# A change to a kernel

A Trainium2 kernel in Tile. Each change is traced through the code before it is run; then its result is given, and at the end why.

## The inputs

From the reference program:

~~~python
D_MODEL = 2048
BATCH = 1
SEQ = 256
DEPTH = 2
HEAD_DIM = 128
N_HEADS = D_MODEL // HEAD_DIM
BRANCH_WIDTH = N_HEADS * HEAD_DIM
DSWA_PATTERNS = ((128, 1), (512, 4), (2048, 16))
N_GROUPS = 3
DSWA_QBLOCK = 128
MOBA_BLOCK = 256
MOBA_TOPK = 3
MOBA_QCHUNK = 16
N_MIXERS = 2
N_A = (DEPTH + 1) // 2
N_B = DEPTH // 2
A_IN_WIDTH = (3 * N_GROUPS + 1) * BRANCH_WIDTH
B_IN_WIDTH = 4 * BRANCH_WIDTH
EPS = 1e-6
NEG = -1e30
kernel_name = "hybrid_dilated_moba_adaln_trunk"
_drawn_inputs = setup_inputs
def setup_inputs(seed: int = 0) -> dict:
    key = jax.random.key(seed)
    ks = jax.random.split(key, 10)
    f32 = jnp.float32
    x = jax.random.normal(ks[0], (BATCH, SEQ, D_MODEL), f32)
    c = jax.random.normal(ks[1], (BATCH, D_MODEL), f32)
    norm_w = 1.0 + 0.02 * jax.random.normal(ks[2], (DEPTH, D_MODEL), f32)
    mod_w = jax.random.normal(ks[3], (DEPTH, D_MODEL, 3 * D_MODEL), f32) * (0.5 * D_MODEL ** -0.5)
    mod_b = 0.02 * jax.random.normal(ks[4], (DEPTH, 3 * D_MODEL), f32)
    a_w_in = jax.random.normal(ks[5], (N_A, D_MODEL, A_IN_WIDTH), f32) * D_MODEL ** -0.5
    a_w_out = jax.random.normal(ks[6], (N_A, BRANCH_WIDTH, D_MODEL), f32) * BRANCH_WIDTH ** -0.5
    b_w_in = jax.random.normal(ks[7], (N_B, D_MODEL, B_IN_WIDTH), f32) * D_MODEL ** -0.5
    b_w_out = jax.random.normal(ks[8], (N_B, BRANCH_WIDTH, D_MODEL), f32) * BRANCH_WIDTH ** -0.5
    final_norm_w = 1.0 + 0.02 * jax.random.normal(ks[9], (D_MODEL,), f32)
    return {"x": x, "c": c, "norm_w": norm_w, "mod_w": mod_w, "mod_b": mod_b,
            "a_w_in": a_w_in, "a_w_out": a_w_out, "b_w_in": b_w_in, "b_w_out": b_w_out,
            "final_norm_w": final_norm_w}
def setup_inputs(seed=0):
    import zlib
    import numpy as np
    out = dict(_drawn_inputs(seed))
    spreads = {}
    factors = {'norm_w': 8.0, 'mod_b': 4.903, 'final_norm_w': 2.791}
    for name, (base, spread) in spreads.items():
        noise = np.random.default_rng([zlib.crc32(name.encode()), seed]).standard_normal(out[name].shape)
        drawn = base * np.exp(spread * noise) if base else spread * noise
        out[name] = __import__('jax').numpy.asarray(drawn.astype(out[name].dtype))
    for name, factor in factors.items():
        out[name] = (out[name] * factor).astype(out[name].dtype)
    return out
~~~

## The kernel

This version passes the check below.

~~~python
import math
from contextlib import ExitStack
import numpy as np
import concourse.bass as bass
import concourse.tile as tile
from concourse import mybir
from concourse.masks import make_identity
from concourse._compat import with_exitstack
F32 = mybir.dt.float32
F32R = mybir.dt.float32r
AF = mybir.ActivationFunctionType
ALU = mybir.AluOpType
AX = mybir.AxisListType
P = 128
S = 256
D = 2048
KC = D // P
H = 16
DH = 128
EPS = 1e-6
SCALE = DH ** -0.5
GC = 512
NB = 4
SLOPES = [2.0 ** (-8.0 * (i + 1) / H) for i in range(H)]
MASKED = -1.0e33
def distance_masks():
    m = np.arange(P)
    def block(tq, tk, rule):
        d = tq[:, None] - tk[None, :]
        return np.where(rule(d), -d.astype(np.float32), np.float32(MASKED)).astype(np.float32)
    near = lambda d: (d >= 0) & (d <= 128)
    every = lambda n: (lambda d: (d >= 0) & (d % n == 0))
    even, odd, low, high = 2 * m, 2 * m + 1, m, m + P
    cols = [block(even, even, near), block(even, odd, near), block(even, even, every(4)), block(even, even, every(16)),
            block(odd, even, near), block(odd, odd, near)]
    cols += [block(q, k, lambda d: d >= 0) for q, k in ((low, low), (high, low), (high, high))]
    return np.ascontiguousarray(np.concatenate(cols, axis=1))
@with_exitstack
def trunk_kernel(ctx: ExitStack, tc: tile.TileContext, x, c, norm_w, mod_w, mod_b, a_w_in, a_w_out,
                 b_w_in, b_w_out, final_norm_w, dmask, out):
    nc = tc.nc
    pool = lambda name, bufs, **k: ctx.enter_context(tc.tile_pool(name=name, bufs=bufs, **k))
    const = pool("const", 1)
    hpool = pool("hpool", 1)
    ypool = pool("ypool", 1)
    rawp = pool("rawp", 5)
    wp = pool("wp", NB)
    tp = pool("tp", 3)
    ptp = pool("ptp", 2)
    tmpp = pool("tmpp", 1)
    maccp = pool("maccp", 2)
    small = pool("small", 4)
    actp = pool("actp", 1)
    PS = bass.MemoryType.PSUM
    ps_acc = pool("ps_acc", 4, space=PS)
    ps_s = pool("ps_s", 1, space=PS)
    ps_t = pool("ps_t", 1, space=PS)
    ps_o = pool("ps_o", 1, space=PS)
    ps_y = pool("ps_y", 1, space=PS)
    ctx.enter_context(tc.manual_schedule())
    x_v = x[0].rearrange("(m a) d -> m a d", a=2)
    x_h = x[0].rearrange("(a p) d -> p a d", a=2)
    out_h = out[0].rearrange("(a p) d -> p a d", a=2)
    xnT = [ypool.tile([P, 8, S], F32, name=f"xnT{i}", tag=f"y{i}") for i in range(2)]
    xin = [ypool.tile([P, D], F32, name=f"xin{i}", tag=f"y{2 + i}") for i in range(2)]
    rows = tp.tile([P, 512], F32, name="t")
    rows_c, rows_n, rows_b, cs = rows[:KC, 0:P], rows[:2 * KC, P:2 * P], rows[:96, 2 * P:3 * P], rows[:KC, 3 * P:]
    nc.scalar.dma_start(rows_c, c.rearrange("o (k p) -> (o k) p", p=P))
    nc.scalar.dma_start(rows_n, norm_w.rearrange("l (k p) -> (l k) p", p=P))
    nc.scalar.dma_start(rows_b, mod_b.rearrange("l (k p) -> (l k) p", p=P))
    gate = const.tile([P, D], F32, name="gate")
    dm = const.tile([P, 9 * P], F32, name="dm")
    ident = const.tile([P, P], F32, name="ident")
    make_identity(nc, ident)
    ones = const.tile([P, P], F32, name="ones")
    nc.gpsimd.memset(ones, 1.0)
    ones_r = const.tile([P, P], F32R, name="ones_r")
    nc.vector.tensor_copy(ones_r, ones)
    nhalf = const.tile([P, 2], F32, name="nhalf")
    nc.gpsimd.memset(nhalf, -0.5)
    ccT = const.tile([P, KC], F32, name="ccT")
    nwT = const.tile([P, 2 * KC], F32, name="nwT")
    mbT = const.tile([P, 96], F32, name="mbT")
    abB = const.tile([P, 2 * KC], F32, name="abB")
    ssp = const.tile([P, 8], F32, name="ssp")
    nc.scalar.activation(cs, rows_c, AF.Silu)
    pst = ps_t.tile([P, 512], F32, name="pst", tag="t")
    nc.tensor.transpose(pst[:, 0:KC], cs, ident[:KC, :KC])
    nc.vector.tensor_copy(ccT, pst[:, 0:KC])
    def start_rows():
        psn = ps_y.tile([P, 512], F32, name="psy", tag="y")
        nc.tensor.transpose(psn[:, 16:48], rows_n, ident[:32, :32])
        nc.tensor.transpose(psn[:, 48:144], rows_b, ident[:96, :96])
        nc.vector.tensor_copy(nwT, psn[:, 16:48])
        nc.vector.tensor_copy(mbT, psn[:, 48:144])
        for l in range(2):
            m1 = mbT[:, 48 * l + 16:48 * l + 32]
            nc.vector.tensor_scalar(m1, m1, 1.0, None, op0=ALU.add)
    slots = {}
    def slot(i, name, dtype=F32):
        if i < 12:
            return actp.tile([P, 1024], dtype, name=name, tag=f"a{i}")
        y = 2 + (i - 12) // 2
        if i % 2 == 0:
            slots[y] = ypool.tile([P, 2048], F32, name=f"ext{y}", tag=f"y{y}")
        return slots[y][:, (i % 2) * 1024:(i % 2 + 1) * 1024]
    def mac(acc, raw, kc, first):
        if first:
            nc.vector.tensor_scalar(acc, raw, ccT[:, kc:kc + 1], None, op0=ALU.mult)
        else:
            nc.vector.scalar_tensor_tensor(acc, raw, ccT[:, kc:kc + 1], acc, op0=ALU.mult, op1=ALU.add)
    STRIPS = [1, 2, 2, 2, 1]
    strip_acc = {}
    start_ps = ps_t.tile([P, 512], F32, name="pst", tag="t")
    start_acc = maccp.tile([P, 1024], F32, name="macc", tag="macc")
    def start_unit(u):
        part, i = 1 - u // 4, u % 4
        raw = rawp.tile([P, 4, 256], F32, name="raw", tag="raw")
        src = mod_w[0, i * 512:(i + 1) * 512, part * D:part * D + 256]
        nc.sync.dma_start(raw, src.rearrange("(c p) n -> p c n", p=P))
        for k in range(4):
            kc = 4 * i + k
            if u < 4 or 4 <= kc < 14:
                mac(start_acc[:, part * 256:(part + 1) * 256], raw[:, k], kc, (u, k) in ((0, 0), (5, 0)))
                continue
            for b in range(2):
                nc.tensor.matmul(start_ps[:, b:b + 1], raw[:, k, b * P:(b + 1) * P], ccT[:, kc:kc + 1],
                                 start=u == 4 and k == 0 and b == 0, stop=False, skip_group_check=True)
    def start_sums(ns):
        for n in ns:
            nc.tensor.matmul(start_ps[:, n:n + 1], start_acc[:, n * P:(n + 1) * P], ones[:, 0:1], start=False,
                             stop=True, skip_group_check=True)
    def strip_unit(s, u):
        w = 256 * STRIPS[s]
        n = 1024 // w
        part, i = divmod(u, KC // n)
        if u == 0:
            strip_acc[s] = maccp.tile([P, 1024], F32, name="macc", tag="macc")
        raw = rawp.tile([P, n, w], F32, name="raw", tag="raw")
        n0 = part * D + sum(STRIPS[:s]) * 256
        nc.sync.dma_start(raw, mod_w[0, i * n * P:(i + 1) * n * P, n0:n0 + w].rearrange("(c p) n -> p c n", p=P))
        for k in range(n):
            mac(strip_acc[s][:, part * w:(part + 1) * w], raw[:, k], i * n + k, i == 0 and k == 0)
    piece_acc = {}
    gate_parts = {}
    def piece_unit(layer, part, half, kc):
        key = (layer, part, half)
        if kc == 0:
            piece_acc[key] = maccp.tile([P, 1024], F32, name="macc", tag="macc")
        raw = rawp.tile([P, 1024], F32, name="raw", tag="raw")
        n0 = part * D + half * 1024
        nc.sync.dma_start(raw, mod_w[layer, kc * P:(kc + 1) * P, n0:n0 + 1024])
        mac(piece_acc[key], raw, kc, kc == 0)
    def column_sums(sums, acc, g, pool, tag):
        pc = pool.tile([P, 512], F32, name="pcs", tag=tag)
        for b in range(4):
            nc.tensor.transpose(pc[:, b * P:(b + 1) * P], acc[:, (4 * g + b) * P:(4 * g + b + 1) * P], ident)
        nc.vector.tensor_reduce(sums[:, 4 * g:4 * g + 4], pc.rearrange("p (b k) -> p b k", b=4), axis=AX.X, op=ALU.add)
    def gate_end(layer, half, n):
        acc = piece_acc[layer, 2, half][:, n * 512:(n + 1) * 512]
        hi, lo = (tp.tile([P, 512], F32R, name="t") for _ in range(2))
        nc.scalar.activation(hi, acc, AF.Copy)
        nc.vector.tensor_tensor(lo, acc, hi.bitcast(F32), op=ALU.subtract)
        gate_parts[n] = (hi, lo)
    def gate_add(half, n):
        pg = ps_y.tile([P, 512], F32, name="psy", tag="y")
        for i in range(2):
            nc.tensor.matmul(pg, ones_r, gate_parts[n][i], start=i == 0, stop=i == 1)
        g = gate[:, half * 1024 + n * 512:half * 1024 + (n + 1) * 512]
        nc.vector.tensor_tensor(g, g, pg, op=ALU.add)
    def piece_end(layer, part, half, n):
        sums = small.tile([P, 8], F32, name="sums")
        column_sums(sums, piece_acc[layer, part, half], n, ps_y, "y")
        k = half * 8 + n * 4
        dst = abB[:, part * 16 + k:part * 16 + k + 4]
        m = 48 + part * 16 + k
        nc.vector.tensor_tensor(dst, sums[:, 4 * n:4 * n + 4], mbT[:, m:m + 4], op=ALU.add)
        if part == 1:
            nc.vector.tensor_tensor(dst, dst, nwT[:, 16 + k:20 + k], op=ALU.mult)
    def add_piece(i0, i1, layer, part, half):
        for kc in range(KC):
            at(i0 + kc * (i1 - i0) // KC, piece_unit, layer, part, half, kc)
        if part == 2:
            for n in range(2):
                at(i1 + 3 + 3 * n, gate_end, layer, half, n)
                at(i1 + 5 + 3 * n, gate_add, half, n)
        else:
            for n in range(2):
                at(i1 + 4 + 2 * n, piece_end, layer, part, half, n)
    def load_gate(layer):
        row = mod_b[layer:layer + 1, 2 * D:3 * D]
        (nc.gpsimd if layer else nc.sync).dma_start(gate, row.to_broadcast([P, D]))
    def rstd_of(ss, n):
        r = small.tile([P, 2], F32, name="rstd")
        nc.gpsimd.tensor_scalar(r[:, :n], ss, 1.0 / D, EPS, op0=ALU.mult, op1=ALU.add)
        nc.gpsimd.tensor_tensor(r[:, :n], r[:, :n], nhalf[:, :n], op=ALU.pow)
        return r
    def split(dst, src):
        hi = dst[:, :, 0]
        nc.scalar.activation(hi, src, AF.Copy)
        nc.vector.tensor_tensor(dst[:, :, 1], src, hi.bitcast(F32), op=ALU.subtract)
    start_r = []
    def start_rstd(tt):
        nc.sync.dma_start(xin[tt], x_v[:, tt])
        ss = small.tile([P, 2], F32, name="ss0")
        sq = tmpp.tile([P, 1024], F32, name="sq", tag="tmp")
        for i in range(2):
            nc.scalar.activation(sq, xin[tt][:, i * 1024:(i + 1) * 1024], AF.Square, accum_out=ss[:, i:i + 1])
        st = small.tile([P, 1], F32, name="ss1")
        nc.gpsimd.tensor_tensor(st, ss[:, 0:1], ss[:, 1:2], op=ALU.add)
        start_r.append(rstd_of(st, 1))
    def start_scale(g, tt):
        xc = xin[tt][:, g * 512:(g + 1) * 512]
        if g:
            nc.vector.tensor_scalar(xc, xc, start_r[tt][:, 0:1], None, op0=ALU.mult)
        else:
            nc.scalar.activation(xc, xc, AF.Copy, scale=start_r[tt][:, 0:1])
    def start_transpose(g, tt):
        pt = (ps_s, ps_o)[tt].tile([P, 512], F32, name="pxt", tag="so"[tt])
        for b in range(4):
            k = 4 * g + b
            nc.tensor.transpose(pt[:, b * P:(b + 1) * P], xin[tt][:, k * P:(k + 1) * P], ident)
        nc.scalar.activation(xnT[g // 2][:, 4 * (g % 2):4 * (g % 2) + 4, tt * P:(tt + 1) * P],
                             pt.rearrange("p (k t) -> p k t", k=4), AF.Copy)
    hA = hpool.tile([P, KC, 2, S], F32R, name="hA", tag="h")
    def strip_end(s):
        n = 2 * STRIPS[s]
        k0 = 2 * sum(STRIPS[:s])
        if s:
            pc = small.tile([P, 8], F32, name="sums")
            for g in range(n // 2):
                column_sums(pc, strip_acc[s], g, *((ps_y, "y"), (ps_t, "t"))[g])
        else:
            pc = start_ps
        ab = small.tile([P, 8], F32, name="ab")
        nc.vector.tensor_tensor(ab[:, 4:4 + n], pc[:, n:2 * n], mbT[:, 16 + k0:16 + k0 + n], op=ALU.add)
        nc.vector.tensor_tensor(ab[:, 4:4 + n], ab[:, 4:4 + n], nwT[:, k0:k0 + n], op=ALU.mult)
        nc.vector.tensor_tensor(ab[:, 0:n], pc[:, 0:n], mbT[:, k0:k0 + n], op=ALU.add)
        hf = tmpp.tile([P, 4, S], F32, name="hf", tag="tmp")
        for b in range(n):
            k = k0 + b
            src = xnT[k // 8][:, k % 8]
            nc.scalar.activation(hA[:, k, 0], src, AF.Identity, scale=ab[:, 4 + b:5 + b], bias=ab[:, b:b + 1])
            nc.vector.tensor_scalar(hf[:, b], src, ab[:, 4 + b:5 + b], ab[:, b:b + 1], op0=ALU.mult, op1=ALU.add)
            nc.vector.tensor_tensor(hA[:, k, 1], hf[:, b], hA[:, k, 0].bitcast(F32), op=ALU.subtract)
            if s == 0 and b == 0:
                finish_converts(True)
    def moving(ps, st, kcs, w, tts, first, last):
        wh, wl = w
        for tt in tts:
            for i, kc in enumerate(kcs):
                o = ps[tt]
                hi, lo = (st(kc)[:, n, tt * P:(tt + 1) * P] for n in range(2))
                f, l = first and i == 0, last and i == len(kcs) - 1
                nc.tensor.matmul(o, hi, wh[:, i], start=f, stop=False, skip_group_check=True)
                nc.tensor.matmul(o, hi, wl[:, i], start=False, stop=False, skip_group_check=True)
                nc.tensor.matmul(o, lo, wh[:, i], start=False, stop=l, skip_group_check=True)
    def stationary(ps, st, kcs, w, first, last):
        wh, wl = w
        for h in range(4):
            o = ps[h // 2][:, h % 2 * S:(h % 2 + 1) * S]
            for i, kc in enumerate(kcs):
                f, l = first and i == 0 and h % 2 == 0, last and i == len(kcs) - 1
                hi, lo = st(kc)[:, 0, :], st(kc)[:, 1, :]
                wc = slice(h * P, (h + 1) * P)
                nc.tensor.matmul(o, wh[:, i, wc], hi, start=f, stop=False, skip_group_check=True)
                nc.tensor.matmul(o, wh[:, i, wc], lo, start=False, stop=False, skip_group_check=True)
                nc.tensor.matmul(o, wl[:, i, wc], hi, start=False, stop=l, skip_group_check=True)
    units, steps, tasks, first_tasks, conv = [], [], {}, {}, {}
    def add_unit(w, u, n0, hold=None, after=-1):
        src = w[u * 256:(u + 1) * 256, n0:n0 + GC].rearrange("(c p) n -> p c n", p=P)
        units.append({"src": src, "hold": hold, "after": after, "first": None, "last": None})
        return len(units) - 1
    def add_step(n, pe):
        i = len(steps)
        steps.append((n, pe))
        if units[n]["first"] is None:
            units[n]["first"] = i
        units[n]["last"] = i
        return i
    def at(i, f, *a):
        tasks.setdefault(i, []).append((f, a))
    def at_once(i, f, *a):
        first_tasks.setdefault(i, []).append((f, a))
    to_finish = []
    def convert(n):
        raw = rawp.tile([P, 2, GC], F32, name="raw", tag="raw")
        nc.sync.dma_start(raw, units[n]["src"])
        if units[n]["hold"] is None:
            wh = wp.tile([P, 2, GC], F32R, name="wh")
            wl = wp.tile([P, 2, GC], F32R, name="wl")
        else:
            wh, wl = (slot(i, "held", F32R).rearrange("p (c n) -> p c n", c=2) for i in units[n]["hold"])
        nc.scalar.activation(wh, raw, AF.Copy)
        to_finish.append((raw, wh, wl))
        conv[n] = (wh, wl)
    def finish_converts(halves=False):
        for raw, wh, wl in to_finish:
            for c in [slice(0, 1), slice(1, 2)] if halves else [slice(0, 2)]:
                nc.vector.tensor_tensor(wl[:, c], raw[:, c], wh[:, c].bitcast(F32), op=ALU.subtract)
        to_finish.clear()
    def plan_conversions():
        ring, held, e, plan = [], {}, -1, {}
        for n, u in enumerate(units):
            if u["hold"] is None:
                free = max(u["after"], units[ring[-NB]]["last"] if len(ring) >= NB else -1)
                ring.append(n)
            else:
                free = max(u["after"], held.get(u["hold"][0], -1))
                held[u["hold"][0]] = u["last"]
            e = max(e, free, u["first"] - 8)
            plan.setdefault(e, []).append(n)
        return plan
    groups = {}
    def group_ps(key):
        if key not in groups:
            groups[key] = [ps_acc.tile([P, GC], F32, name="acc", tag="acc") for _ in range(2)]
        return groups[key]
    act = {}
    ys = {}
    def act_of(l, j, p):
        if (l, j, p) not in act:
            act[l, j, p] = slot(slot_of(l, j, p), f"act{l}{j}{p}")
        return act[l, j, p]
    def heads_of(l, j, p):
        return act[l, j, p].rearrange("p (h t) -> p h t", h=4)
    def tokens_of(l, j, p, hh):
        return act[l, j, p].rearrange("p (a n) -> p a n", a=2)[:, :, hh * P:(hh + 1) * P]
    def y_of(l, j):
        if (l, j) not in ys:
            ys[l, j] = ypool.tile([P, 4, 2, S], F32R, name=f"y{l}{j}", tag=f"y{j}")
        return ys[l, j]
    def bias_exp(ps, dmc, slope, parts, t):
        n, w = len(parts), parts[-1].stop
        l, m, nm = (small.tile([P, 2], F32, name=i, bufs=8 if i == "l" else None) for i in ("l", "m", "nm"))
        nc.vector.scalar_tensor_tensor(t[:, :w], dmc, slope / SCALE, ps[:, :w], op0=ALU.mult, op1=ALU.add)
        for i, c in enumerate(parts):
            nc.vector.tensor_reduce(m[:, i:i + 1], t[:, c], axis=AX.X, op=ALU.max)
        nc.vector.tensor_scalar(nm[:, :n], m[:, :n], -SCALE, None, op0=ALU.mult)
        for i, c in enumerate(parts):
            nc.scalar.activation(t[:, c], t[:, c], AF.Exp, bias=nm[:, i:i + 1], scale=SCALE, accum_out=l[:, i:i + 1])
        return l
    def normalize(t, l, parts):
        n = len(parts)
        rl = small.tile([P, 2], F32, name="rl")
        nc.vector.reciprocal(rl[:, :n], l[:, :n])
        for i, c in enumerate(parts):
            nc.vector.tensor_scalar(t[:, c], t[:, c], rl[:, i:i + 1], None, op0=ALU.mult)
    def transpose_p(t, n):
        pt = ps_t.tile([P, 512], F32, name="pst", tag="t")
        for b in range(n):
            nc.tensor.transpose(pt[:, b * P:(b + 1) * P], t[:, b * P:(b + 1) * P], ident)
        pT = ptp.tile([P, 4, P], F32, name="pT")
        nc.scalar.activation(pT[:, :n], pt[:, :n * P].rearrange("p (b q) -> p b q", b=n), AF.Copy)
        return pT
    def item_a(j, hh, tt, base, offsets):
        st = {}
        head = 4 * j + hh
        tok = slice(tt * P, (tt + 1) * P)
        blocks = [(0, slice(0, S)), (1, tok), (2, tok)]
        order = blocks if tt == 0 else blocks[1:] + blocks[:1]
        parts = [slice(0, 512)]
        def s0():
            ps = ps_s.tile([P, 512], F32, name="pss", tag="s")
            n = 0
            for g, ks in order:
                w = ks.stop - ks.start
                nc.tensor.matmul(ps[:, n:n + w], heads_of("A", j, f"q{g}")[:, hh, tok],
                                 heads_of("A", j, f"k{g}")[:, hh, ks], start=True, stop=True)
                n += w
            st["t"] = tp.tile([P, 512], F32, name="t")
            st["l"] = bias_exp(ps, dm[:, 256 * tt:256 * tt + 512], SLOPES[head], parts, st["t"])
        def s1():
            normalize(st["t"], st["l"], parts)
        def s2():
            st["pT"] = transpose_p(st["t"], 4)
        def s3():
            po = ps_o.tile([P, 512], F32, name="po", tag="o")
            vs = []
            for g, ks in order:
                vs += [tokens_of("A", j, f"v{g}", hh)[:, a] for a in ((0, 1) if g == 0 else (tt,))]
            for n, vv in enumerate(vs):
                nc.tensor.matmul(po[:, 0:P], vv, st["pT"][:, n], start=n == 0, stop=n == 3)
            y = small.tile([P, S], F32, name="ysb", bufs=2)
            nc.vector.tensor_tensor(y[:, 0:P], po[:, 0:P], heads_of("A", j, "z")[:, hh, tok], op=ALU.mult)
            split(y_of("A", j)[:, hh:hh + 1, :, tt::2], y[:, None, 0:P])
        for n, f in zip(offsets, (s0, s1, s2, s3)):
            at(base + n, f)
    def item_b(j, hh, base, offsets):
        st = {}
        head = 4 * j + hh
        parts = [slice(0, P), slice(P, 3 * P)]
        def s0():
            ps = ps_s.tile([P, 512], F32, name="pss", tag="s")
            for tt, c in enumerate(parts):
                nc.tensor.matmul(ps[:, c], heads_of("B", j, "q")[:, hh, tt * P:(tt + 1) * P],
                                 heads_of("B", j, "k")[:, hh, :(tt + 1) * P], start=True, stop=True)
            st["t"] = tp.tile([P, 512], F32, name="t")
            st["l"] = bias_exp(ps, dm[:, 768:1152], SLOPES[head], parts, st["t"])
        def s1():
            normalize(st["t"], st["l"], parts)
        def s2():
            st["pT"] = transpose_p(st["t"], 3)
        def s3():
            v = tokens_of("B", j, "v", hh)
            po = ps_o.tile([P, 512], F32, name="po", tag="o")
            for tt in range(2):
                for a in range(tt + 1):
                    nc.tensor.matmul(po[:, tt * P:(tt + 1) * P], v[:, a], st["pT"][:, tt + a],
                                     start=a == 0, stop=a == tt)
            y = small.tile([P, S], F32, name="ysb", bufs=2)
            nc.vector.tensor_tensor(y, po[:, 0:S], heads_of("B", j, "z")[:, hh], op=ALU.mult)
            split(y_of("B", j)[:, hh:hh + 1], y[:, None])
        for n, f in zip(offsets, (s0, s1, s2, s3)):
            at(base + n, f)
    PARTS = ["v0", "v1", "v2", "z", "q0", "k0", "q1", "k1", "q2", "k2"]
    PARTS_B = ["v", "z", "q", "k"]
    COL = {"z": 9}
    for g in range(3):
        COL[f"q{g}"], COL[f"k{g}"], COL[f"v{g}"] = 3 * g, 3 * g + 1, 3 * g + 2
    COL_B = {"q": 0, "k": 1, "v": 2, "z": 3}
    SLOTS_A = [list(range(10)), [10, 11, 12, 13, 14, 15, 0, 1, 2, 3],
               [4, 5, 6, 7, 8, 9, 10, 11, 0, 1], [2, 3, 4, 5, 6, 7, 8, 9, 10, 11]]
    XI = [0, 1, 2, 3]
    HOLD = [(4, 5), (6, 7), (8, 9), (10, 11)]
    EARLY = 6
    def slot_of(l, j, p):
        return SLOTS_A[j][PARTS.index(p)] if l == "A" else 4 + (4 * j + PARTS_B.index(p)) % 8
    wA, wB = a_w_in[0], b_w_in[0]
    st_a = lambda kc: hA[:, kc]
    def product(p, key, st, n, u, first, last):
        def pe():
            kcs = (2 * u, 2 * u + 1)
            if p[0] != "v":
                stationary(group_ps(key), st, kcs, conv[n], first, last)
            else:
                moving(group_ps(key), st, kcs, conv[n], (0, 1), first, last)
        return add_step(n, pe)
    def evac_partial(key, s):
        _, l, j, p = key
        for n, ps in enumerate(groups[key]):
            dst = act_of(l, j, p)[:, n * GC:(n + 1) * GC]
            if s == 0:
                nc.scalar.activation(dst, ps, AF.Copy)
            else:
                nc.vector.tensor_tensor(dst, dst, ps, op=ALU.add)
    def evac(l, j, p):
        for n, ps in enumerate(groups[l, j, p]):
            dst = act_of(l, j, p)[:, n * GC:(n + 1) * GC]
            nc.scalar.activation(dst, ps, AF.Silu if p[0] == "z" else AF.Copy)
    def silu_in_place(l, j, p):
        nc.scalar.activation(act[l, j, p], act[l, j, p], AF.Silu)
    first_parts = [(0, p) for p in PARTS] + [(1, p) for p in PARTS[:EARLY]]
    u0 = 0
    for s, width in enumerate(STRIPS):
        i0 = len(steps)
        for j, p in first_parts:
            for u in range(u0, u0 + width):
                n = add_unit(wA, u, COL[p] * D + j * GC)
                i = product(p, (s, "A", j, p), st_a, n, u, u == u0, u == u0 + width - 1)
            at_once(i, evac_partial, (s, "A", j, p), s)
            if s == len(STRIPS) - 1 and p == "z":
                at(i + 1, silu_in_place, "A", j, p)
        u0 += width
        if s < len(STRIPS) - 1:
            loads = 8 * STRIPS[s + 1]
            for t in range(loads):
                at(i0 + t * (len(steps) - i0 - 5) // loads, strip_unit, s + 1, t)
            at(len(steps) - 3, strip_end, s + 1)
    first_end = len(steps)
    for i in range(6):
        at(i // 2, start_scale, 1 + i // 2, i % 2)
        at(2 * i + 1, start_transpose, 1 + i // 2, i % 2)
    for j in range(1, 4):
        i0 = len(steps)
        for i in range(8):
            base = i0 + i if j == 1 else i0 + 1 + 2 * i
            item_a(j - 1, i // 2, i % 2, base, (0, 1, 2, 4) if j == 1 else (0, 1, 3, 5))
        for n, p in enumerate(PARTS[EARLY:] if j == 1 else PARTS):
            for u in range(8):
                m = add_unit(wA, u, COL[p] * D + j * GC)
                i = product(p, ("A", j, p), st_a, m, u, u == 0, u == 7)
            at_once(i + 6 if j == 1 and n == 0 else i, evac, "A", j, p)
    at(first_end - 60, load_gate, 0)
    at(first_end - 50, lambda: nc.sync.dma_start(dm, dmask))
    pieces = [(0, 2, 0), (0, 2, 1), (1, 0, 0), (1, 0, 1), (1, 1, 0), (1, 1, 1)]
    span = (first_end + 16, len(steps) - 8)
    for n, piece in enumerate(pieces):
        add_piece(*(span[0] + (n + k) * (span[1] - span[0]) // len(pieces) for k in range(2)), *piece)
    def out_steps(l, w, epilogue, hold):
        w = w[0]
        st = lambda kc: ys[l, kc // 4][:, kc % 4]
        def step(g, u, n=None, tts=(0, 1)):
            n = add_unit(w, u, g * GC) if n is None else n
            def pe():
                moving(group_ps(("o", l, g)), st, (2 * u, 2 * u + 1), conv[n], tts, u == 0, u == 7)
            return add_step(n, pe)
        b0 = len(steps)
        for g in range(2):
            for u in range(6):
                step(g, u)
        for u in (6, 7):
            for g in range(2):
                i = step(g, u)
                if u == 7:
                    at_once(i, epilogue, g, (0, 1))
        for u in range(8):
            i = step(2, u)
        at_once(i, epilogue, 2, (0, 1))
        both = 0 if hold else 4
        for u in range(both):
            step(3, u)
        ns = {u: add_unit(w, u, 3 * GC, HOLD[u] if hold and u < 4 else None, b0 + 12 if hold else -1) for u in range(both, 8)}
        for u in range(both, 8):
            mid = step(3, u, ns[u], (0,))
        at_once(mid, epilogue, 3, (0,))
        for u in range(both, 8):
            i = step(3, u, ns[u], (1,))
        at_once(i, epilogue, 3, (1,))
        return b0, mid, i
    X = {}
    def load_x(g):
        X[g] = slot(XI[g], f"x{g}").rearrange("p (a n) -> p a n", a=2)
        nc.gpsimd.dma_start(X[g], x_h[:, :, g * GC:(g + 1) * GC])
    def epilogue(l):
        def f(g, tts):
            ps = groups["o", l, g]
            tmp = tmpp.tile([P, 2, GC], F32, name="tmp", tag="tmp")
            for tt in tts:
                nc.vector.tensor_tensor(tmp[:, tt], ps[tt], gate[:, g * GC:(g + 1) * GC], op=ALU.mult)
            for tt in tts:
                nc.vector.tensor_tensor(X[g][:, tt], X[g][:, tt], tmp[:, tt], op=ALU.add)
                nc.scalar.activation(tmp[:, tt], X[g][:, tt], AF.Square,
                                     accum_out=ssp[:, tt * 4 + g:tt * 4 + g + 1])
        return f
    def total_rstd(tt):
        st = small.tile([P, 1], F32, name="ss1")
        nc.vector.tensor_reduce(st, ssp[:, tt * 4:tt * 4 + 4], axis=AX.X, op=ALU.add)
        return rstd_of(st, 1)
    b0, mid, last = out_steps("A", a_w_out, epilogue("A"), True)
    for i in range(8):
        item_a(3, i // 2, i % 2, b0 + i, (0, 1, 2, 4))
    at(b0 - 10, load_x, 0)
    at(b0 - 10, load_x, 1)
    at(b0 + 12, load_x, 2)
    at(b0 + 12, load_x, 3)
    hB_box = []
    rB, hfB = {}, {}
    def norm_b(tt):
        r = total_rstd(tt)
        rB[tt] = small.tile([P, P], F32, name="diag", bufs=2)
        nc.scalar.activation(rB[tt], ident, AF.Copy, scale=r[:, 0:1])
    def norm_transpose(tt, g):
        if not hB_box:
            hB_box.append(hpool.tile([P, KC, 2, S], F32R, name="hB", tag="h"))
        pt = (ps_s, ps_o, ps_t, ps_y)[g].tile([P, 512], F32, name="pxt", tag="soty"[g])
        for b in range(4):
            nc.tensor.matmul(pt[:, b * P:(b + 1) * P], X[g][:, tt, b * P:(b + 1) * P], rB[tt], start=True, stop=True)
        hf = tp.tile([P, 4, P], F32, name="t")
        hs = tmpp.tile([P, 2, P], F32, name="hs", tag="tmp")
        n = 3 - g % 2
        for b in range(4):
            k = 4 * g + b
            src, a, s = pt[:, b * P:(b + 1) * P], abB[:, 16 + k:17 + k], abB[:, k:k + 1]
            if b < n:
                nc.vector.tensor_scalar(hf[:, b], src, a, s, op0=ALU.mult, op1=ALU.add)
            else:
                nc.scalar.activation(hs[:, b - n], src, AF.Identity, scale=a, bias=s)
        hfB[tt, g] = (n, hf[:, :n], hs[:, :4 - n])
    def norm_split(tt, g):
        n, hf, hs = hfB[tt, g]
        split(hB_box[0][:, 4 * g:4 * g + n, :, tt * P:(tt + 1) * P], hf)
        split(hB_box[0][:, 4 * g + n:4 * g + 4, :, tt * P:(tt + 1) * P], hs)
    for tt, i in enumerate((mid, last)):
        at_once(i, norm_b, tt)
        for g, n in enumerate((4, 6, 9, 11) if tt == 0 else (4, 5, 6, 8)):
            at_once(i + n, norm_transpose, tt, g)
            at(i + n, norm_split, tt, g)
    st_b = lambda kc: hB_box[0][:, kc]
    for j in range(4):
        i0 = len(steps)
        if j:
            for i in range(4):
                item_b(j - 1, i, i0 + 1 + 4 * i, (0, 1, 3, 5))
        for p in PARTS_B:
            col = COL_B[p] * D + j * GC
            if j == 0 and p == "v":
                ns = [add_unit(wB, u, col, HOLD[u] if u < 4 else None)
                      for u in range(8)]
                for tt in range(2):
                    for u, n in enumerate(ns):
                        def pe(n=n, u=u, tt=tt, key=("B", j, p)):
                            moving(group_ps(key), st_b, (2 * u, 2 * u + 1), conv[n], (tt,), u == 0, u == 7)
                        i = add_step(n, pe)
            else:
                for u in range(8):
                    i = product(p, ("B", j, p), st_b, add_unit(wB, u, col), u, u == 0, u == 7)
            at_once(i, evac, "B", j, p)
        if j == 0:
            at(i0, load_gate, 1)
        if j in (1, 2):
            add_piece(i0, i0 + 32, 1, 2, j - 1)
    b0, mid, last = out_steps("B", b_w_out, epilogue("B"), False)
    for i in range(4):
        item_b(3, i, b0 + 2 * i, (0, 1, 2, 4))
    fw = []
    def load_fw():
        for i in range(2):
            fw.append(slot(4 + i, f"fw{i}"))
            nc.gpsimd.dma_start(fw[i], final_norm_w[None, i * 1024:(i + 1) * 1024].to_broadcast([P, 1024]))
    at(b0, load_fw)
    def times_fw(g, tt):
        f = fw[g // 2][:, (g % 2) * GC:(g % 2 + 1) * GC]
        nc.vector.tensor_tensor(X[g][:, tt], X[g][:, tt], f, op=ALU.mult)
    def finish(tt):
        r = total_rstd(tt)
        for g in range(4):
            o = X[g][:, tt]
            if g == 3:
                f = fw[1][:, GC:]
                nc.vector.scalar_tensor_tensor(o, o, r[:, 0:1], f, op0=ALU.mult, op1=ALU.mult)
            elif g == 1:
                nc.scalar.activation(o, o, AF.Copy, scale=r[:, 0:1])
            else:
                nc.vector.tensor_scalar(o, o, r[:, 0:1], None, op0=ALU.mult)
            (nc.scalar if g % 2 else nc.sync).dma_start(out_h[:, tt, g * GC:(g + 1) * GC], o)
    for n in range(6):
        at(mid - 5 + n, times_fw, n // 2, n % 2)
    at_once(mid, finish, 0)
    at_once(last, finish, 1)
    plan = plan_conversions()
    for u in range(8):
        start_unit(u)
        if u in (1, 2):
            start_rstd(u - 1)
            start_scale(0, u - 1)
        if u == 3:
            start_transpose(0, 0)
            start_rows()
        if u == 4:
            start_transpose(0, 1)
            start_sums((2, 3))
    early = plan.pop(-1)
    convert(early[0])
    start_sums((0, 1))
    strip_end(0)
    finish_converts()
    for n in early[1:]:
        convert(n)
        finish_converts()
    for i, (n, pe) in enumerate(steps):
        pe()
        for f, a in first_tasks.get(i, []):
            f(*a)
        finish_converts()
        for m in plan.get(i, []):
            convert(m)
        for f, a in tasks.get(i, []):
            f(*a)
_INS = ["x", "c", "norm_w", "mod_w", "mod_b", "a_w_in", "a_w_out", "b_w_in", "b_w_out", "final_norm_w"]
_OUTS = [((1, S, D), "float32")]
def kernel(**inputs):
    import numpy as _np
    import concourse.bacc as _bacc
    import concourse.tile as _tile
    from concourse import mybir as _mybir
    from concourse.bass_utils import run_bass_kernel_spmd as _run
    nc = _bacc.Bacc("TRN2", target_bir_lowering=False, num_devices=1)
    arrays, args = {}, []
    given = {name: _np.ascontiguousarray(inputs[name]) for name in _INS}
    given["dmask"] = distance_masks()
    for name, a in given.items():
        arrays[f"in_{name}_dram"] = a
        args.append(nc.dram_tensor(f"in_{name}_dram", a.shape, _mybir.dt.from_np(a.dtype), kind="ExternalInput").ap())
    for i, (shape, dtype) in enumerate(_OUTS):
        dt = _mybir.dt.from_np(_np.dtype(dtype))
        args.append(nc.dram_tensor(f"out_{i}_dram", shape, dt, kind="ExternalOutput").ap())
    with _tile.TileContext(nc) as tc:
        trunk_kernel(tc, *args)
    r = _run(nc, [arrays], core_ids=[0])
    return r.results[0]["out_0_dram"]
~~~

## The check

Each version is built for the chip and then run in the instruction-level simulator with its race detector on. The run must end, and the outputs must be finite and agree with the reference within bounds. A version can fail by a data race, a semaphore race, a deadlock, NaN or inf, wrong values, a read of memory that it has not written, or a refusal by the build. The simulator fills memory that was never written with NaN and refuses most reads of bytes that still belong to an earlier tile. Tile gives a tile its slot at its first write; tiles of one tag take their slots in the order in which the code first writes them, while other ready work may be reordered; a deadlock over slots is found when the kernel is built. The race detector takes semaphore waits and drains, with what follows from them, as order. Queue order serves between TensorE's matmuls and transposes, except in the row-tile case below; on another engine it does not order a compute instruction's write after an earlier compute instruction's read, whatever the distance. It also counts as data races, when nothing orders them, two engines on one PSUM bank and 32-partition quadrant, reads included; two matmuls from different row tiles of one tiling mode into one bank and quadrant; and two Pool instructions in which different Q7 cores both read or both write the same 16 partitions, the cores being counted from each operand's start partition. A wait on an engine's compute instruction covers its earlier compute instructions. Most reads of SBUF or PSUM bytes last written under another tensor's name are refused, padding included.

## Change 1, to the kernel above

~~~diff
--- before.py
+++ after.py
@@ -266,17 +266,26 @@
                 nc.tensor.matmul(o, wh[:, i, wc], hi, start=f, stop=False, skip_group_check=True)
                 nc.tensor.matmul(o, wh[:, i, wc], lo, start=False, stop=False, skip_group_check=True)
                 nc.tensor.matmul(o, wl[:, i, wc], hi, start=False, stop=l, skip_group_check=True)
+    def stationary_head(ps, st, kcs, w, h, first, last):
+        wh, wl = w
+        wc = slice(h * P, (h + 1) * P)
+        for i, kc in enumerate(kcs):
+            both = st(kc).rearrange("p a t -> p (a t)")
+            nc.tensor.matmul(ps, wh[:, i, wc], both, start=first and i == 0, stop=False, skip_group_check=True)
+            nc.tensor.matmul(ps[:, 0:S], wl[:, i, wc], both[:, 0:S], start=False, stop=last and i == len(kcs) - 1,
+                             skip_group_check=True)
     units, steps, tasks, first_tasks, conv = [], [], {}, {}, {}
     def add_unit(w, u, n0, hold=None, after=-1):
         src = w[u * 256:(u + 1) * 256, n0:n0 + GC].rearrange("(c p) n -> p c n", p=P)
         units.append({"src": src, "hold": hold, "after": after, "first": None, "last": None})
         return len(units) - 1
-    def add_step(n, pe):
+    def add_step(ns, pe):
         i = len(steps)
-        steps.append((n, pe))
-        if units[n]["first"] is None:
-            units[n]["first"] = i
-        units[n]["last"] = i
+        steps.append((ns, pe))
+        for n in ns if isinstance(ns, tuple) else (ns,):
+            if units[n]["first"] is None:
+                units[n]["first"] = i
+            units[n]["last"] = i
         return i
     def at(i, f, *a):
         tasks.setdefault(i, []).append((f, a))
@@ -316,6 +325,9 @@
         if key not in groups:
             groups[key] = [ps_acc.tile([P, GC], F32, name="acc", tag="acc") for _ in range(2)]
         return groups[key]
+    def head_ps(key, h):
+        return groups.setdefault((key, h), None) or groups.update(
+            {(key, h): ps_acc.tile([P, GC], F32, name="acc", tag="acc")}) or groups[key, h]
     act = {}
     ys = {}
     def act_of(l, j, p):
@@ -436,6 +448,26 @@
             else:
                 moving(group_ps(key), st, kcs, conv[n], (0, 1), first, last)
         return add_step(n, pe)
+    def whole_part(l, j, p, st, w, col):
+        key = (l, j, p)
+        ns = [add_unit(w, u, col) for u in range(8)]
+        def pe(us, hs):
+            for h in hs:
+                for u in us:
+                    stationary_head(head_ps(key, h), st, (2 * u, 2 * u + 1), conv[ns[u]], h, u == 0, u == 7)
+        def evac_head(h):
+            ps = groups[key, h]
+            dst = act_of(l, j, p)[:, h * S:(h + 1) * S]
+            nc.scalar.activation(dst, ps[:, S:2 * S], AF.Copy)
+            nc.vector.tensor_tensor(dst, dst, ps[:, 0:S], op=ALU.add)
+            if p[0] == "z" and h == 3:
+                nc.scalar.activation(act[l, j, p], act[l, j, p], AF.Silu)
+        for us in ((0, 1), (2,), (3,), (4,), (5,), (6, 7)):
+            for hs in [(h,) for h in range(4)] if len(us) == 2 else [range(4)]:
+                i = add_step(tuple(ns[u] for u in us), lambda us=us, hs=hs: pe(us, hs))
+                if us[-1] == 7:
+                    at_once(i, evac_head, hs[0])
+        return i
     def evac_partial(key, s):
         _, l, j, p = key
         for n, ps in enumerate(groups[key]):
@@ -474,13 +506,16 @@
     for j in range(1, 4):
         i0 = len(steps)
         for i in range(8):
-            base = i0 + i if j == 1 else i0 + 1 + 2 * i
+            base = i0 - 5 + i if j == 1 else i0 + 1 + 2 * i
             item_a(j - 1, i // 2, i % 2, base, (0, 1, 2, 4) if j == 1 else (0, 1, 3, 5))
         for n, p in enumerate(PARTS[EARLY:] if j == 1 else PARTS):
+            if p[0] != "v":
+                whole_part("A", j, p, st_a, wA, COL[p] * D + j * GC)
+                continue
             for u in range(8):
                 m = add_unit(wA, u, COL[p] * D + j * GC)
                 i = product(p, ("A", j, p), st_a, m, u, u == 0, u == 7)
-            at_once(i + 6 if j == 1 and n == 0 else i, evac, "A", j, p)
+            at_once(i, evac, "A", j, p)
     at(first_end - 60, load_gate, 0)
     at(first_end - 50, lambda: nc.sync.dma_start(dm, dmask))
     pieces = [(0, 2, 0), (0, 2, 1), (1, 0, 0), (1, 0, 1), (1, 1, 0), (1, 1, 1)]
@@ -592,6 +627,9 @@
                         def pe(n=n, u=u, tt=tt, key=("B", j, p)):
                             moving(group_ps(key), st_b, (2 * u, 2 * u + 1), conv[n], (tt,), u == 0, u == 7)
                         i = add_step(n, pe)
+            elif p != "v":
+                i = whole_part("B", j, p, st_b, wB, col)
+                continue
             else:
                 for u in range(8):
                     i = product(p, ("B", j, p), st_b, add_unit(wB, u, col), u, u == 0, u == 7)
~~~

### Trace

**1. Diff hunk by hunk.**
- `stationary_head`: per-head matmuls, 512 moving columns of `wh` and 256 of `wl`, into one bank.
- `add_step`: one step may name several units.
- `head_ps`: one "acc" tile (4 bufs) per head, keyed `(key, h)`.
- `whole_part`/`evac_head`: 12 steps per part, four banks, act slots written by ScalarE then VectorE.
- The j == 1 items move from `i0 + i` to `i0 - 5 + i`; the `i + 6` evacuation delay goes.
- Every A part past the strips, and every B part, other than "v" uses `whole_part`.

**2. Arithmetic.** `both` is `[P, 2, S]` flattened to 512 F32R columns: hi in 0:256, lo in 256:512. The first matmul gives wh·hi and wh·lo; the second adds wl·hi into columns 0:256. `evac_head` copies `ps[:, S:2*S]` and adds `ps[:, 0:S]`, giving the same three products as before. 512 fp32 is 2048 bytes, exactly one bank, and 512 is the legal moving width.

**3. Accumulation bits.** `start=first and i == 0` fires once per head, on the 512-wide matmul at u == 0. The Trainium skill's PSUM page says such a matmul clears the bits of its whole bank and sets those of the columns it writes. All 512 columns are therefore set, and later matmuls add. Each head has its own tile, hence its own bank, so interleaving heads clears nothing foreign. Columns 256:512 never see `stop=True`; is that harmful? The same page says the last flag has no observable effect, and the calls carry `skip_group_check=True`. Builder bookkeeping beyond that is not printed.

**4. `head_ps`.** First call: `setdefault` stores and returns None, `update` returns None, and `groups[key, h]` is returned. Later calls return the stored tile, provided it is truthy. The tuple `((l,j,p),h)` collides with no other key.

**5. Step loop.** For `(0,1)`: four steps, heads 0 to 3. For `(2,)` to `(5,)`: one step each over `range(4)`. For `(6,7)`: four steps, each followed by `evac_head`. Defaults `us=us, hs=hs` bind the loop values. Each head gets u = 0..7 in order. Heads 0..3 cover all 1024 act columns before the in-place Silu at h == 3.

**6. Weight ring.** A conversion at step e has its `wl` finished after the `pe()` of e+1, so e must be at most first − 2. With a part starting at s: units 0,1 use s..s+3; 2..5 use s+4..s+7; 6,7 use s+8..s+11. Unit 4 waits for unit 0 (s+3), used at s+6; unit 5 at s+3, used s+7; unit 6 at s+4, used s+8; unit 7 at s+5, used s+8. The next part starts at s+12: its unit 0 waits for s+6, unit 1 for s+7, units 2 and 3 for s+11, used at s+16 and s+17. If a "v" part follows, its unit 2 waits for s+11 and is used at s+14. After the B two-pass v, starting at t, unit 4 ends at t+12 and z starts at t+16. Every margin holds.

**7. PSUM slots.** A whole part needs all four "acc" slots; are they free? Each earlier group is evacuated through `at_once` on its final step, before the next step's `pe`. Head 0 of the next part takes a slot whose readers are already issued. ScalarE's copy and VectorE's add on one bank are ordered by their shared `dst`.

**8. Moved items.** Let F be `first_end`. In the last strip (16 steps) the ten j = 0 parts finish at F−7, and the z Silu runs at F−12. The first `s0` is at F−5, so its inputs are written. `dm` is loaded at F−50. The first `s3`, at F−1, writes tag y0, last `xnT[0]`, whose final reads are in `strip_end(4)`, issued at the end of strip 3.

Does q1 of j = 1 overwrite slot a0 (v0 of j = 0) too soon? The last `s3` is at F−5+7+4 = F+6; the first `evac_head` follows step F+8. Removing the delay is covered by that.

**9. Other act slots.** j = 2 starts at F+48; its items end 20 steps in. q1 there goes to slot 10 (v0 of j = 1), evacuated after step 24+36. In j = 3, v2 goes to slot 4 at step 23, after step 20. In B, items end at i0+18 of a 44-step loop, before the next loop reuses slots. `load_x` and `HOLD` are relative to `b0`, where item_a(3) ends at b0+11, before b0+12.

**10. Tag "t", three slots, with shifted pieces.** There are 48+108+108 = 264 steps, so pieces span F+16..F+256, 40 each. Piece 0's `gate_end` falls at F+59 and F+62, its `gate_add` at F+61 and F+64. The j = 2 items have `s0` at F+49, 51, ..., 63 and `s2` three later. Can this deadlock?

At F+59 t4, t5 and hi are live, so lo waits for t4's transposes at F+60. t6 (F+61) waits for a slot, t5's at F+62 or one freed by `gate_add` at F+61. t7 (F+63) waits for t6's at F+64.

In each case TensorE is the releaser. Its preceding `pe` needs only `wh`/`wl` finished before the blocked VectorE write (step 6). `pst` is freed by an earlier ScalarE copy, `po` by an earlier VectorE multiply, and the acc banks at F+64 by the F+55 `evac`, issued before those tasks. No releaser depends on the blocked write, so no cycle appears.

B's `gate_end` calls fall at i0+35 and i0+38, clear of items.

**11. Pieces and `macc`.** Piece 2 starts at F+96, after piece 0's accumulator is read at F+62. The last `piece_end` is at F+262, before `abB` is used.

**12. Weighing.** No fault was found. The riskiest new access is `evac_head`'s write into slot a0, closed by F+6 preceding F+8. Residual doubt lies in the "t" contention of step 10 and the missing stop on columns 256:512. The forecast is a pass.

Verdict before the run: it passes the check (chance of passing: 85 in 100).

### Result

The version passed the check. It also gave the right result on a Trainium2 chip.

## Why change 1 passed

A near version deadlocked:

~~~text
DeadlockException: Deadlock detected!
Tile raw_4771 (needed by I-4772, InstDMACopy from kernel.py::297) is waiting for a slot of tag 'raw' (without tag= or offset=, a tile's tag is its name) of pool 'rawp' (bufs=5); all of that tag's slots are held by raw_4564, raw_4686, raw_4691, raw_4743, raw_4748.
Tile actA1q1_4608 (needed by I-4609, InstActivation from kernel.py::461) is waiting for a slot of tag 'a0' of pool 'actp' (bufs=1); all of that tag's slots are held by actA0v0_287.
Tile po_4641 (needed by I-4642, InstMatmult from kernel.py::395) is waiting for a slot of tag 'o' of pool 'ps_o' (bufs=1); all of that tag's slots are held by po_4612.
[cut]
~~~

From that version to this one:

~~~diff
--- before.py
+++ after.py
@@ -507,5 +507,5 @@
         i0 = len(steps)
         for i in range(8):
-            base = i0 + i if j == 1 else i0 + 1 + 2 * i
+            base = i0 - 5 + i if j == 1 else i0 + 1 + 2 * i
             item_a(j - 1, i // 2, i % 2, base, (0, 1, 2, 4) if j == 1 else (0, 1, 3, 5))
         for n, p in enumerate(PARTS[EARLY:] if j == 1 else PARTS):
~~~

The riskiest place is the first `evac_head` of q1 for j = 1. `SLOTS_A` gives it tag a0, a one-buffer slot that v0 of j = 0 holds until the last `s3` of `item_a(0, …)` has read it. `whole_part` runs that evacuation after step first_end + 8. With `base = i0 - 5 + i` the last `s3` is issued at first_end − 5 + 7 + 4 = first_end + 6, so the slot can be freed first.

The near version has `base = i0 + i`, which puts the `s3` calls at first_end + 4 to first_end + 11, four of them behind the evacuation. Its message shows that: the InstActivation for actA1q1 waits for a0, held by actA0v0. Likely the following VectorE add of `evac_head` waits for that ScalarE copy and blocks the multiply that would free po_4612, so the matmul for po_4641 stops TensorE before the remaining `s3` reads of v0. The raw wait is likely a consequence; the message is cut.

The deciding rule, that a slot's release must not depend on its taker's blocked write or on work queued behind that write, comes from the code's issue order and the message. The kernel before the change was protected by `at_once(i + 6 …)`: first_end + 7 + 6 = first_end + 13, after first_end + 11.

The trace in hindsight. The forecast was right. Step 8 decided it: last `s3` at first_end + 6, first `evac_head` after first_end + 8, on the very slot that the near version's message names. One detail of step 8 is false: `xnT[0]` holds k = 0 to 7, so its final reads are in `strip_end(2)`, issued at the end of strip 1, while `strip_end(4)` reads only k = 14 and 15 in `xnT[1]`; the reads are earlier than stated, so the step's conclusion stands. The recount agrees for the ring margins of step 6, the 48+108+108 steps, the pieces of 40, and the "t" waits at first_end + 59 to + 64. The two doubts of step 12, contention on tag "t" and the absent `stop=True` on columns 256:512, are settled for the build and simulator by the pass, and for the values on the chip by the right result there. Step 3 left builder bookkeeping open because it is not printed; the pass settles that too.

To carry over. When an evacuation's step changes in a hand-ordered kernel with one-buffer tags, compute the step of the last read of the slot's old tile and check that it is issued before the new tile's first write, since the queued write can block the engines that must do that read.
